# A change to a kernel

A Trainium2 kernel in raw Bass. Each change is traced through the code before it is run; then its result is given, and at the end why.

## The inputs

From the reference program:

~~~python
D_MODEL = 1024
BATCH = 1
SEQ = 256
DEPTH = 2
EPS = 1e-5
HEAD_DIM = 64
SSD_HEADS = 8
SSD_WIDTH = SSD_HEADS * HEAD_DIM
SSD_GROUPS = 2
SSD_STATE = 128
SSD_CHUNK = 128
CONV_K = 4
XBC_WIDTH = SSD_WIDTH + 2 * SSD_GROUPS * SSD_STATE
MOBA_HEADS = 4
MOBA_WIDTH = MOBA_HEADS * HEAD_DIM
MOBA_BLOCK = 256
MOBA_TOPK = 3
MOBA_QBLOCK = 64
SWA_HEADS = 4
SWA_KV_HEADS = 2
SWA_WIDTH = SWA_HEADS * HEAD_DIM
SWA_KV_WIDTH = SWA_KV_HEADS * HEAD_DIM
SWA_WINDOW = 128
SWA_BLOCK = 128
MIX_WIDTH = SSD_WIDTH + MOBA_WIDTH + SWA_WIDTH
N_IN = SSD_WIDTH + XBC_WIDTH + SSD_HEADS + 3 * MOBA_WIDTH + SWA_WIDTH + 2 * SWA_KV_WIDTH
PEER_HEADS = 8
PEER_TOPK = 16
PEER_NKEYS = 128
PEER_EXPERTS = PEER_NKEYS * PEER_NKEYS
PEER_DKEY = 256
PEER_HALF = PEER_DKEY // 2
PEER_CHUNK = 128
NSA_HEADS = 8
NSA_HEAD_DIM = 64
NSA_KV_HEADS = 2
NSA_GROUP = NSA_HEADS // NSA_KV_HEADS
NSA_WIDTH = NSA_HEADS * NSA_HEAD_DIM
KV_WIDTH = NSA_KV_HEADS * NSA_HEAD_DIM
CMP_LEN = 32
CMP_STRIDE = 16
def setup_inputs(seed=0):
    out = dict(first_inputs(seed))
    for name, value in second_inputs(seed + 1).items():
        if name != "x":
            out[name + "_2"] = value
    return out
def setup_inputs(seed=0):
    import zlib
    import numpy as np
    out = dict(_drawn_inputs(seed))
    spreads = {}
    factors = {'norm2_g': 2.884,
     'conv_b': 4.935,
     'ssd_norm_g': 3.953,
     'moba_norm_g': 4.514,
     'swa_sinks': 3.444,
     'swa_norm_g': 4.372,
     'ffn1_pre_g_2': 2.911,
     'ffn1_post_g_2': 3.714,
     'nsa_out_g_2': 3.427,
     'ret_gn_g_2': 6.096,
     'mix_post_g_2': 3.098,
     'xa_pre_g_2': 3.483,
     'xa_post_g_2': 3.343,
     'ffn2_pre_g_2': 5.3,
     'ffn2_post_g_2': 7.359}
    for name, (base, spread) in spreads.items():
        noise = np.random.default_rng([zlib.crc32(name.encode()), seed]).standard_normal(out[name].shape)
        drawn = base * np.exp(spread * noise) if base else spread * noise
        out[name] = __import__('jax').numpy.asarray(drawn.astype(out[name].dtype))
    for name, factor in factors.items():
        out[name] = (out[name] * factor).astype(out[name].dtype)
    return out
~~~

## The kernel

This version passes the check below. Parts that the changes do not touch are left out, as marked.

~~~python
from contextlib import ExitStack
import concourse.bass as bass
import numpy as np
from concourse import mybir
F32 = mybir.dt.float32
F32R = mybir.dt.float32r
BF16 = mybir.dt.bfloat16
U32 = mybir.dt.uint32
ALU = mybir.AluOpType
ACT = mybir.ActivationFunctionType
AX = mybir.AxisListType
P = 128
DEPTH = 2
D = 1024
T = 256
# ... lines 16 to 24 left out
HD = 64
# ... lines 26 to 32 left out
GROUPS = T // 8
# ... lines 34 to 36 left out
AHEAD = CHOOSE + GROUPS // 4 + 2
# ... lines 38 to 54 left out
C_ID, C_STRICT, C_KEEP, C_CAUS, C_BAND, C_IOTA, C_END = np.cumsum([0, 128, 128, 384, 256, 384, 128]).tolist()
# ... lines 56 to 74 left out
    def fill(self, name, n, bank=None, times=1, parts=0, of=None, last=None, start=0):
# ... lines 76 to 93 left out
def plan_first(before=None):
# ... lines 95 to 141 left out
    p.fill("eT", 2, bank=4)
    p.fill("G", 2, bank=6, times=GROUPS)
# ... lines 144 to 148 left out
    for n, (layer, t, u) in enumerate(expert_order()):
# ... lines 150 to 223 left out
def groups_behind(n):
    return range(max(2 * (n - LEAD) - 1, 0), max(min(2 * (n - LEAD) + 1, GROUPS), 0))
# ... lines 226 to 230 left out
class At:
# ... lines 232 to 235 left out
    def bank(self, name, i=0):
        return self.ps[:, self.plan.fills[name, i][0], :]
# ... lines 238 to 243 left out
    def filled(self, name, i=0, it=0):
        if (name, i) in self.plan.last_part:
            return self.part(self.plan, self.l, *self.plan.last_part[name, i]).done()
        b, _, n = self.plan.fills[name, i]
        return self.bf[b], self.l * self.plan.fill_count[b] + it + (self.plan.fill_base[b] + n + 1)
# ... lines 249 to 253 left out
    def empty_sem(self, name, i=0):
        return self.be[self.plan.fills[name, i][0]]
# ... lines 256 to 296 left out
def column(ap, n):
    a = ap.shape[1]
    return ap.rearrange("p (a o) -> p a o", o=1).broadcast_to([ap.shape[0], a, n])
def row(ap, n):
    a = ap.shape[1]
    return ap.rearrange("p (o a) -> p o a", o=1).broadcast_to([ap.shape[0], n, a])
def two_mixers_and_peer_then_nsa_retention_memory(nc, a, out, gates_dram, mem_dram, ada_dram):
    firsts = [plan_first()]
    firsts.append(plan_first(firsts[0]))
    second = plan_second(firsts[1])
    ctx = ExitStack()
    with ctx:
# ... lines 309 to 316 left out
        scr_at = -(-nc.sbuf_base // 32) * 32
        scr = sb("scr", 6144)
# ... lines 319 to 347 left out
        def S(name):
            if name not in signals:
                signals[name] = sem(name)
            return signals[name]
        def expert_part(l, it, n):
            return Part(it + (firsts[l].turn_base + firsts[l].turns - TURNS), n, piece_sems)
        def part(plan, l, name, i, after=0):
# ... lines 355 to 364 left out
        iota = cst[:, C_IOTA:C_IOTA + P]
        def view(buf, at_, n, pat=None, **kw):
            v = buf[:, at_:at_ + n]
            return v.rearrange(pat, **kw) if pat else v
# ... lines 369 to 380 left out
        xs = view(scr, 0, 1024, "p (a n) -> p a n", a=TT)
        xdt = view(scr, 1024, 1024, "p (a n) -> p a n", a=TT)
        Aseg = view(scr, 2048, 768, "p (b n) -> p b n", b=2)
        tmpA = view(work, 0, 1024, "p (b n) -> p b n", b=2)
        tmpX = view(scr, 2048, 2048, "p (a n) -> p a n", a=TT)
        final_g = view(scr, 4864, D)
        hT_all = hT[:, :, :].rearrange("p c t -> p (c t)")
        def ada_bias(c):
            b, at_ = (scr, 0) if c < 4 else (hT_all, 8)
            return b[0:1, (c - at_) * NBLK:(c - at_ + 1) * NBLK]
        late_acc = [view(mod, NBLK * c, NBLK) for c in ADA_BACK]
        def late_sub(s):
            j = s % LATE_BUFS
            return view(*(((scr, 3328), (scr, 3840), (scr, 4352), (scr, 4864), (scr, 5376), (work, 14888),
                           (work, 15400))[j]), NBLK)
        qT = view(work, 0, 4096, "p (c t) -> p c t", c=16)
        sc = view(work, 8192, 4096, "p (g n) -> p g n", g=32)
        sc2 = view(work, 12288, 4096, "p (g n) -> p g n", g=32)
        cand = view(work, 8192, 16 * PCOLS, "p (g n) -> p g n", g=16)
        sc_c = view(work, 12288, 16 * PCOLS, "p (g n) -> p g n", g=16)
        onehot = nc.alloc_sbuf_tensor_at("position_hot", [P, 256, PK], BF16, offset=work_at + 4 * 8192)
        keys = nc.alloc_sbuf_tensor_at("chosen_keys", [P, 16, 2, PK], BF16, offset=scr_at + 4 * 1024)
        V16 = view(scr, 0, 512, "p (g k) -> p g k", g=32)
        I16u = view(scr, 512, 512).bitcast(U32).rearrange("p (g k) -> p g k", g=32)
        Vc = view(scr, 1536, 256, "p (g k) -> p g k", g=16)
        Cu = view(scr, 1792, 256).bitcast(U32).rearrange("p (g k) -> p g k", g=16)
        Cd = view(scr, 3840, 1024).bitcast(U32).rearrange("p (g k) -> p g k", g=4)
        Cf = view(scr, 2048, 1024, "p (g k) -> p g k", g=4)
# ... lines 409 to 417 stand in the diff
        ada_row = [scr[0:1, c:c + NBLK // 2] for c in (512, 5888)]
        def ada_sub(s):
            return view(work, 14336 + NBLK * (s % 4), NBLK)
        gates_in = view(scr, 768, 4096, "p (b g i t) -> p b g i t", b=2, g=16, i=8)
        gact = [view(b, at_ + 1024 * j, 1024, "p (u c t) -> p u c t", u=2, c=2)
                for b, at_, n in ((mod, 2048, 3), (rowp, 0, 3), (work, 0, 14)) for j in range(n)]
        def parts_at(name, shape, at_):
            return nc.alloc_sbuf_tensor_at(name, shape, F32R, offset=at_)
        raw = ring[:, 0:2, :].rearrange("p s (r n) -> p (s r) n", r=2)
        upper = parts_at("weights_upper", [P, 2, PART], ring_at + 4 * 2 * TILE)
        lower = parts_at("weights_lower", [P, 2, PART], ring_at + 4 * 3 * TILE)
        step = (hT_at - mod_at) // (4 * T)
        hT1_span = parts_at("hT1_span", [P, step + KC, T], mod_at)
        hT_up = hT1_span[:, step:step + KC, :]
        hT1 = hT_up, hT1_span[:, 0:KC, :]
        hT1_both = [hT1_span[:, c:c + step + 1:step, :] for c in range(KC)]
# ... lines 434 to 448 left out
        sgate = view(scr, 2048, 1024, "p (b n) -> p b n", b=2)
        sup = view(scr, 3072, 1024, "p (b n) -> p b n", b=2)
# ... lines 451 to 458 left out
        near = [view(b, at_ + 384 * j, 384) for b, at_, n in ((h_all, 0, 5), (work, 9648, 3)) for j in range(n)]
        sel = [view(b, at_ + 384 * j, 384) for b, at_, n in
               ((work, 10800, 3), (work, 1024, 2), (scr, 3072, 2), (work, 14336, 1)) for j in range(n)]
        ro = view(work, 3072, 1024, "p (a n) -> p a n", a=TT)
        Zsum = view(scr, 2048, 960, "p (s j n) -> p s j n", s=2, j=JP)
        retm = view(work, 14832, RH * 384, "p (h n) -> p h n", h=RH)
        memnT = view(scr, 0, 2048, "p (c t) -> p c t", c=KC)
        tmpB = view(scr, 2048, 1024, "p (b n) -> p b n", b=2)
        onsa = view(mod, 0, 1024, "p (a n) -> p a n", a=TT)
        hidc = view(scr, 4096, 512)
        hidcT = view(scr, 4608, 128)
        hidrep = view(scr, 4736, 512, "p (k g n) -> p k g n", k=2, g=2)
        kcT = view(scr, 5248, 32)
        vcbd = view(scr, 5280, 512, "p (g r d) -> p g r d", g=2, r=4)
        cS = view(scr, 5792, 240)
        cPad = view(mod, R2["end"] + 484, 512)
        cPT = view(scr, 4096, 512)
# ... lines 476 to 481 left out
        rS = [view(b, at_ + 384 * j, 384) for b, at_ in ((mod, 0), (scr, 2048)) for j in range(2)]
# ... lines 483 to 493 left out
        def _(sp):
# ... lines 495 to 522 left out
            for l in range(DEPTH):
# ... lines 524 to 530 left out
                def spill(n):
                    for j in range(2):
                        sp.wait_ge(*k.emptied("G", j, 2 * n + 1))
                    sp.dma_start(gates_dram[n], gates_out[n % 2]).then_inc(gates_spilled[n % 2], 16)
                def fetch(n):
                    if n < 2:
                        for b in range(2):
                            sp.wait_ge(gates_spilled[b], l * (16 * GROUPS // 4) + (16 * GROUPS // 4 + 16))
                    else:
                        sp.wait_ge(S("gated"), l * (2 * TURNS) + 4 * (n - 1))
# ... lines 541 to 560 left out
                for n, (layer, t, u) in enumerate(expert_order()):
# ... lines 562 to 571 left out
                    if 0 <= n - LEAD - RAW - 1 < GROUPS // 2:
                        spill(n - LEAD - RAW - 1)
                    if n == LEAD + RAW + GROUPS // 2 + 1:
# ... lines 575 to 582 left out
            for l in range(DEPTH):
                load_raw(second, l, a["parts2"])
# ... lines 585 to 590 left out
        def _(g):
# ... lines 592 to 605 left out
            for l in range(DEPTH):
                g.wait_ge(*part(firsts[l], 0, "wq", 7).lower())
                for n in range(POOLED):
# ... lines 609 to 611 left out
                    g.tensor_tensor(lower[:, p_.r % SPLIT, :], raw[:, p_.r, :],
                                    upper[:, p_.r % SPLIT, :].bitcast(F32), ALU.subtract).then_inc(lower_ready, 1)
        @block.tensor
        def _(pe):
# ... lines 616 to 725 left out
            def by_token_halves(p_, banks, cols, src, chunks, lo_up, signal):
# ... lines 727 to 730 left out
                for t in range(TT):
                    for n in range(2):
                        for j, c in enumerate(chunks):
# ... lines 734 to 737 left out
                    for j, c in enumerate(chunks):
# ... lines 739 to 817 left out
            for l in range(DEPTH):
# ... lines 819 to 826 left out
                for i, c_ in enumerate(ADA_FRONT if l == 0 else ()):
# ... lines 828 to 830 left out
                    for c in range(ADA_DVE, KC):
                        mm(k.bank("ada", i), cT[:, c:c + 1].broadcast_to([P, P]), w[:, c, :], start=(c == ADA_DVE),
# ... lines 833 to 953 left out
                def first_layer(n, t, u):
# ... lines 955 to 957 left out
                    else:
                        second = ("Ux1", t) if u else ("Ux0", 0, t - AHEAD)
                        pe.wait_ge(*k.free(*second))
                        doubled(expert_part(l, 0, n), (k.bank("U", u), k.bank(*second[:2])), hT1, hT1_both)
                def ada_rows(n):
                    for tile in range(ADA_TILES if l + 1 < DEPTH else 0):
                        if ada_sub_step(KC * tile + KC - 1) + 2 == n:
                            pe.wait_ge(*k.free("row", tile))
                            pe.wait_ge(S("ada_used"), KC * tile + KC)
                            mm(k.bank("row", tile)[0:1, :], ones[:, 0:1], ada_acc[tile % 2], start=True, stop=True,
                               skip_group_check=True).then_inc(k.fill_sem("row", tile), 1)
                order = expert_order()
                for n in range(LEAD):
                    first_layer(n, *order[n][1:])
                pe.wait_ge(S("chosen"), l + 1)
                for i in range(2):
                    pe.wait_ge(*k.free("eT", i))
                    for j in range(4 - 2 * i):
                        m = nc.tensor.transpose(k.bank("eT", i)[:, j * P:(j + 1) * P],
# ... lines 977 to 988 stand in the diff
                    for i in groups_behind(n):
                        gate_group(i)
                for i in range(4):
                    pe.wait_ge(*k.free("acc", i))
                    mm(k.bank("acc", i), zeros, cst[:, 0:NBLK], start=True, stop=False, skip_group_check=True)
                def last_piece(up, lo):
                    for t_ in range(TT):
                        for src, w in ((hid_lo, up), (hid_up, up), (hid_up, lo)):
                            for c in range(2):
                                for dh in range(2):
                                    m = mm(k.bank("acc", 2 * t_ + dh), src[:, 1, c, t_ * P:(t_ + 1) * P],
                                           w[:, c, dh * NBLK:(dh + 1) * NBLK], start=False, stop=False,
                                           skip_group_check=True)
                            if t_ == TT - 1 and src is hid_up and w is up:
                                m.then_inc(upper_used, 1)
                        if t_ == TT - 1:
# ... lines 1005 to 1008 left out
                def second_layer(n, t, u):
# ... lines 1010 to 1020 left out
                    pe.wait_ge(S("gated"), l * (2 * TURNS) + t * 2 + (u + 1))
# ... lines 1022 to 1034 left out
            for l in range(DEPTH):
                k = at(second, l)
# ... lines 1037 to 1102 left out
                for i in range(4):
                    s = i // 2
                    p_ = part(second, l, "cw1", i)
# ... lines 1106 to 1221 left out
        def _(act):
# ... lines 1223 to 1234 left out
            def take(k, name, i, dst, func=ACT.Copy, src=None, **kw):
                act.wait_ge(*k.filled(name, i))
                f(dst, k.bank(name, i) if src is None else src, func, **kw).then_inc(k.empty_sem(name, i), 1)
# ... lines 1238 to 1254 left out
            def upper_tokens(k, name, signal, banks=range(4), to=hT_up):
                for i in banks:
                    act.wait_ge(*k.filled(name, i))
# ... lines 1258 to 1260 left out
            act.dma_start(scr[0:1, 0:4 * NBLK], a["ada_b"][0:1, 0:4 * NBLK]).then_inc(S("mod_bias"), 16)
# ... lines 1262 to 1266 left out
            def row1_in(l, c0=0):
                act.dma_start(rowp[:, c0:], a["row1"][l:l + 1, c0:].broadcast_to([P, R1["end"] - c0]))\
# ... lines 1269 to 1271 left out
            def mod_back(c0, c1):
                for b in range(2):
                    act.wait_ge(ada_kept[b], 16 * (c1 * D // NBLK))
                act.dma_start(mod[:, c0 * D:c1 * D], ada_dram[0:1, c0 * D:c1 * D].broadcast_to([P, (c1 - c0) * D]))\
                    .then_inc(S("mod_in"), 16)
            act.dma_start(rowp[:, 0:D], a["row1"][0:1, 0:D].broadcast_to([P, D])).then_inc(S("n1_in"), 16)
# ... lines 1278 to 1285 left out
            for l in range(DEPTH):
# ... lines 1287 to 1290 left out
                for i, c_ in enumerate(ADA_FRONT if l == 0 else ()):
                    if i == len(ADA_FRONT) - 1:
                        upper_tokens(k, "hT", "upper1", (0, 1))
                    take(k, "ada", i, mod[:, c_ * NBLK:(c_ + 1) * NBLK])
# ... lines 1295 to 1297 left out
                def late_take(*tiles):
                    for j in tiles if l == 0 else ():
                        c = ADA_BACK[j]
                        take(k, "late", j, mod[:, c * NBLK:(c + 1) * NBLK])
# ... lines 1302 to 1315 left out
                for i in range(4):
                    if i:
                        ahead("xbc", i)
                    take(k, "xbc", i, xpad[:, 2 * i:2 * i + 2, 3:259])
# ... lines 1320 to 1339 left out
                take(k, "mq", 0, mqk[:, 0:2, :], scale=HD ** -0.5)
                take(k, "mq", 1, mqk[:, 2:4, :])
                late_take(0, 1)
                if l == 0:
                    for i in range(4):
                        take(k, "mT", i, mem_t[:, 2 * i:2 * i + 2, :])
# ... lines 1346 to 1350 left out
                def decays(i):
                    for j in (i, i + 1):
                        take(k, "seg", j, Ldec[:, j, :], ACT.Exp, src=k.bank("seg", j)[:, 0:384])
                decays(0)
                ahead("sq", 0)
                take(k, "sq", 0, sqk[:, 0:2, :], scale=HD ** -0.5)
                decays(2)
                ahead("sq", 1)
                take(k, "sq", 1, sqk[:, 2:4, :])
# ... lines 1360 to 1364 left out
                for t in range(TT):
                    take(k, "z", t, zs[:, t, :], ACT.Silu)
                for i in range(ATT_H):
                    take(k, "mPT", i, mP[:, i, :], src=k.bank("mPT", i)[:, 0:384])
                decays(6)
                for i in range(ATT_H):
                    take(k, "sPT", i, sP[:, i, :], src=k.bank("sPT", i)[:, 0:384])
# ... lines 1372 to 1384 left out
                for i in range(8):
                    ahead("wq", i)
                    for e in range(2):
                        act.wait_ge(*k.filled("wq", 2 * i + e))
# ... lines 1389 to 1393 left out
                for i in range(8):
                    g_ = 16 * (i % 2) + 4 * (i // 2)
                    take(k, "s", i, sc[:, g_:g_ + 4, :])
                late_take(4, 5)
                def gelu(n, t, u):
                    act.wait_ge(*expert_part(l, 0, n).done())
                    if t >= AHEAD:
                        act.wait_ge(S("gated"), l * (2 * TURNS) + (2 * (t - AHEAD) + 2))
                    mine = gact[t % AHEAD][:, u, :, :]
                    if t < AHEAD or l == 0:
                        f(mine, k.bank("U", u), ACT.Gelu).then_inc(k.empty_sem("U", u), 1)
# ... lines 1405 to 1413 left out
                def gates(i):
                    n = i // 2
                    act.wait_ge(gates_spilled[n % 2], l * (16 * GROUPS // 4) + (16 * (n // 2) + 16))
                    for j in range(2):
                        act.wait_ge(*k.filled("G", j, i))
                        f(gates_out[n % 2][:, :, 8 * (i % 2) + 4 * j:8 * (i % 2) + 4 * j + 4],
                          k.bank("G", j).rearrange("p (t i) -> p i t", t=4), ACT.Copy)\
                            .then_inc(k.empty_sem("G", j), 1)
                def ada_take(tile):
                    act.wait_ge(*k.filled("row", tile))
# ... lines 1424 to 1428 left out
                    m.then_inc(k.empty_sem("row", tile), 1)
                for n, (layer, t, u) in enumerate(expert_order()):
# ... lines 1431 to 1434 left out
                    if l + 1 < DEPTH:
# ... lines 1436 to 1440 left out
                        if n == 112:
                            act.wait_ge(S("gated"), 2 * (AHEAD + 3))
                            mod_back(2, 5)
                        if n == 118:
                            act.wait_ge(S("gated"), 2 * (AHEAD + 6))
# ... lines 1446 to 1455 left out
                    if n == 2 * AHEAD:
# ... lines 1457 to 1459 left out
                        else:
                            act.dma_start(final_g, a["final_g"].rearrange("(o n) -> o n", o=1).broadcast_to([P, D]))\
# ... lines 1462 to 1473 left out
            act.wait_ge(S("gated"), DEPTH * 2 * TURNS)
            def rows(l, name, n, signal):
                act.dma_start(mod[:, R2[name]:R2[name] + n],
                              a["row2"][bass.ds(l, 1), R2[name]:R2[name] + n].broadcast_to([P, n]))\
                    .then_inc(S(signal), 16)
            upper_part(part(second, 0, "f1gu", 0))
# ... lines 1480 to 1489 left out
            for t in range(TT):
# ... lines 1491 to 1493 left out
                if t == 0:
                    upper_part(part(second, 0, "f1gu", 1))
# ... lines 1496 to 1499 left out
            for l in range(DEPTH):
                k = at(second, l)
                def upper_gains(name, g0):
                    for i in range(4):
                        act.wait_ge(*k.filled(name, i))
# ... lines 1505 to 1509 left out
                def ahead(name, first_, n=1):
                    parts_ahead(second, l, name, first_, n)
                def first_halves_of(name, dst, i, signal, **kw):
                    for e in range(2):
                        act.wait_ge(*k.filled(name, 2 * i + e))
                        act.sem_inc(S("held"), 1)
                        m = f(dst[:, 2 * i + e, :], k.bank(name, 2 * i + e)[:, 0:T], ACT.Copy, **kw)
                    m.then_inc(S(signal), 1)
                def after(n, name, i, factor):
# ... lines 1519 to 1523 left out
                    else:
                        act.wait_ge(*k.filled(name, i))
# ... lines 1526 to 1530 left out
                def ffn(name, n):
# ... lines 1532 to 1543 left out
                    for i in range(0, FC, 2):
                        j = i // 2
                        past = n // 3 * (FC // 2) + j
                        def first_halves(dst, part_):
                            for e in range(2):
                                act.wait_ge(*k.filled(name + "gu", 2 * part_ + e))
                                act.sem_inc(S("held"), 1)
                                m = f(dst[:, e * T:(e + 1) * T], k.bank(name + "gu", 2 * part_ + e)[:, 0:T], ACT.Copy)
# ... lines 1552 to 1566 left out
                    if name == "f2" and l + 1 < DEPTH:
                        upper_part(part(second, l + 1, "f1gu", 0))
# ... lines 1569 to 1572 left out
                    elif l + 1 < DEPTH:
                        upper_part(part(second, l + 1, "f1gu", 1))
# ... lines 1575 to 1578 left out
                for i in range(2):
                    ahead("nin", i)
                    take(k, "nin", i, qn[:, 2 * i:2 * i + 2, :], scale=HD ** -0.5)
                ahead("nin", 2, 2)
                for i in range(4, 6):
                    c = 2 * (i % 2)
                    ahead("nin", i)
                    take(k, "nin", i, kk[:, c:c + 2, :])
                ahead("nsv", 0, 2)
                for t in range(TT):
                    act.wait_ge(*k.filled("nsv", t))
                    act.sem_inc(S("held"), 1)
                    f(stat(152 + 24 * t, 24), k.bank("nsv", t)[:, 256:280], ACT.Sigmoid)
                for t in range(TT):
                    f(vt2[:, t, 0:256], k.bank("nsv", t)[:, 0:256], ACT.Copy).then_inc(k.empty_sem("nsv", t), 1)
                softmax_exp(near, NSA_H, 40, 56, "wmax", l + 1, "wexp")
                for i in range(2):
                    ahead("ret", i)
                    take(k, "ret", i, qr[:, 2 * i:2 * i + 2, :])
                softmax_exp(sel, NSA_H, 88, 104, "lmax", l + 1, "lexp")
                for i in range(2):
                    ahead("ret", 2 + i)
                    take(k, "ret", 2 + i, kr[:, 2 * i:2 * i + 2, :])
                ahead("rv", 0, 2)
                for i in range(NSA_H):
                    take(k, "wPT", i, near[i], src=k.bank("wPT", i)[:, 0:384])
                ahead("cw1", 0, 4)
                act.wait_ge(*k.filled("hid"))
                f(hidc[0:30, :], k.bank("hid")[0:30, :], ACT.Silu).then_inc(k.empty_sem("hid"), 1)
                for i in range(NSA_H):
                    take(k, "lPT", i, sel[i], src=k.bank("lPT", i)[:, 0:384])
# ... lines 1610 to 1613 left out
                act.wait_ge(*k.filled("lO", 1))
# ... lines 1615 to 1619 left out
                for t in range(TT):
                    take(k, "rg", t, gr[:, t, :], ACT.Silu)
# ... lines 1622 to 1643 left out
                for i in range(4):
                    if i % 2 == 0:
                        ahead("xv", i, 2)
                    take(k, "xv", i, vx[:, i % 2, (i // 2) * NBLK:(i // 2 + 1) * NBLK])
# ... lines 1648 to 1652 left out
                for i in range(XH):
# ... lines 1654 to 1658 left out
                    m.then_inc(k.empty_sem("xS", i), 1)
                for i in range(XH):
                    take(k, "xPT", i, PTx[:, i, :])
# ... lines 1662 to 1675 left out
        def _(v):
            def mean_squares(parts, n):
                for j, (src, junk) in enumerate(parts):
# ... lines 1679 to 1686 left out
            def take(k, name, i, dst, src=None, scale=1.0):
                v.wait_ge(*k.filled(name, i))
                v.tensor_scalar(dst, k.bank(name, i) if src is None else src, scale, None, ALU.mult)\
                    .then_inc(k.empty_sem(name, i), 1)
            def masked_max(k, name, i, bias, dst, heads, top):
                v.wait_ge(*k.filled(name, i))
                v.sem_inc(S("held"), 1)
                for t in range(TT):
                    c = slice(0, P) if t == 0 else slice(P, 3 * P)
                    j = top + t * heads + i
                    m = v.tensor_tensor_reduce(out=dst[:, c], in0=k.bank(name, i)[:, c], in1=bias[:, c],
                                               scale=1.0, scalar=LOWEST, op0=ALU.add, op1=ALU.max,
                                               accum_out=st[:, j:j + 1])
                m.then_inc(k.empty_sem(name, i), 1)
            def lower_part(p_):
# ... lines 1702 to 1704 left out
                v.tensor_tensor(lower[:, s, :], raw[:, p_.r, :], upper[:, s, :].bitcast(F32), ALU.subtract)\
# ... lines 1706 to 1710 left out
            def lower_tokens(k, name, lower_, signal, before, banks=range(4), upper_=hT_up):
                for n, i in enumerate(banks):
                    v.wait_ge(S(signal), before + (n + 1))
                    v.tensor_tensor(lower_[:, 2 * i:2 * i + 2, :].rearrange("p c t -> p (c t)"), k.bank(name, i),
                                    upper_[:, 2 * i:2 * i + 2, :].bitcast(F32).rearrange("p c t -> p (c t)"),
                                    ALU.subtract).then_inc(k.empty_sem(name, i), 1)
# ... lines 1717 to 1722 left out
            for l in range(DEPTH):
# ... lines 1724 to 1745 left out
                for i, c_ in enumerate(ADA_FRONT if l == 0 else ()):
# ... lines 1747 to 1809 left out
                for tap in range(1, 4):
# ... lines 1811 to 1818 left out
                    if tap == 1:
                        ahead("wint", 0)
                        ahead("wint", 1)
                        for t in range(TT):
                            take(k, "wint", t, vt[:, t, :], src=k.bank("wint", t)[:, 0:392])
# ... lines 1824 to 1830 left out
                    elif tap == 2:
# ... lines 1832 to 1834 left out
                        v.tensor_scalar(eq, y, 1.0, None, ALU.is_equal)
# ... lines 1836 to 1854 left out
                def seg_in(i):
                    if i >= 2:
                        v.wait_ge(*k.filled("seg", i - 2))
# ... lines 1858 to 1882 left out
                for t in range(TT):
                    v.wait_ge(*k.filled("xs", t))
                    v.tensor_tensor(xdt[:, t, :].rearrange("p (h d) -> p h d", d=HD),
                                    k.bank("xs", t).rearrange("p (h d) -> p h d", d=HD),
                                    column(stat(136 + 8 * t, 8), HD), ALU.mult)
                    v.tensor_tensor(xs[:, t, :].rearrange("p (h d) -> p h d", d=HD),
                                    k.bank("xs", t).rearrange("p (h d) -> p h d", d=HD),
                                    column(rowp[:, R1["dsk"]:R1["dsk"] + 8], HD), ALU.mult)\
                        .then_inc(k.empty_sem("xs", t), 1)
                for g_ in range(2):
                    v.wait_ge(*k.filled("cb", g_))
                    v.tensor_tensor(cbm[:, g_, :], k.bank("cb", g_)[:, 0:384], keep, ALU.mult)\
                        .then_inc(k.empty_sem("cb", g_), 1)
# ... lines 1896 to 1901 left out
                v.tensor_tensor(halves(224, 4), sink, halves(200, 4), ALU.subtract)
# ... lines 1903 to 1922 left out
                for name, c0, rc in (("mO", 512, 232), ("sO", 768, 240)):
                    v.wait_ge(*k.filled(name))
                    for t in range(TT):
                        m = v.tensor_tensor(h[:, t, c0:c0 + 256].rearrange("p (h d) -> p h d", d=HD),
                                            k.bank(name)[:, t * T:(t + 1) * T].rearrange("p (h d) -> p h d", d=HD),
                                            column(stat(rc + 4 * t, 4), HD), ALU.mult)
                    m.then_inc(k.empty_sem(name), 1)
                v.drain()
                parts = [(t, c0, 256, g0) for c0, g0 in ((512, R1["moba"]), (768, R1["swa"])) for t in range(TT)]
                mean_squares([(h[:, t, c0:c0 + n], tmpA[:, j // 2, (j % 2) * n:(j % 2 + 1) * n])
                              for j, (t, c0, n, _) in enumerate(parts)], [256] * 4)
                rstd("one", 2 * l + 1, EPS1)
                for j, (t, c0, n, g0) in enumerate(parts):
# ... lines 1936 to 1938 left out
                for t in range(TT):
                    v.wait_ge(*k.filled("y", t))
                    v.tensor_tensor(h[:, t, 0:SSD_W], k.bank("y", t), xs[:, t, :], ALU.add)\
                        .then_inc(k.empty_sem("y", t), 1)
# ... lines 1943 to 1964 left out
                for nb in range(2):
                    c = slice(nb * NBLK, (nb + 1) * NBLK)
                    for t in range(TT):
                        if nb == 1 and t == 0:
                            v.wait_ge(S("early1"), l + 1)
                        else:
                            v.wait_ge(*k.filled("wout", 2 * nb + t))
                        v.tensor_tensor(tmpA[:, t, :], k.bank("wout", 2 * nb + t), mod[:, 2 * D:3 * D][:, c], ALU.mult)\
                            .then_inc(k.empty_sem("wout", 2 * nb + t), 1)
# ... lines 1974 to 1985 left out
                for i in range(8):
# ... lines 1987 to 1990 left out
                    for e in range(2):
                        v.tensor_tensor(qT[:, 2 * i + e, :], k.bank("wq", 2 * i + e)[:, T:2 * T], qT[:, 2 * i + e, :],
                                        ALU.add).then_inc(k.empty_sem("wq", 2 * i + e), 1)
# ... lines 1994 to 2016 left out
                for a0, a1, n, at_ in ((0, PROWS, PK, 0), (PROWS, PK, 4, PROWS * PK)):
                    shape = [P, 16, a1 - a0, n]
                    v.tensor_tensor(cand[:, :, at_:at_ + (a1 - a0) * n].rearrange("p g (a b) -> p g a b", b=n),
                                    pair[:, :, 0, a0:a1].rearrange("p g (a o) -> p g a o", o=1).broadcast_to(shape),
                                    pair[:, :, 1, 0:n].rearrange("p g (o b) -> p g o b", o=1).broadcast_to(shape),
# ... lines 2022 to 2025 left out
                v.tensor_tensor(gate, Vc[:, :, :], Vc[:, :, 0:1].broadcast_to([P, 16, PK]), ALU.subtract)\
# ... lines 2027 to 2029 left out
                for j, (op, n) in enumerate(((ALU.logical_shift_right, 4), (ALU.bitwise_and, 15),
# ... lines 2031 to 2038 left out
                v.scalar_tensor_tensor(out=Cf[:, 2, :], in0=Cf[:, 2, :], scalar=float(PROWS - PROWS * PK // 4),
                                       in1=Cf[:, 0, :], op0=ALU.add, op1=ALU.subtract)
                v.tensor_tensor(Cf[:, 3, :], Cf[:, 3, :], Cf[:, 1, :], ALU.subtract)
# ... lines 2042 to 2045 left out
                for e in range(2):
                    n = POOLED + 1 + 4 * e
                    v.drain()
                    v.tensor_tensor(onehot[:, :, :], column(Cf[:, e, :], PK), row(iota[:, 0:PK], 256), ALU.is_equal)
                    lower_part(expert_part(l, 0, n))
                    v.drain()
                    o = onehot[:, :, :].rearrange("p (g k) j -> p g k j", g=16)
                    v.tensor_tensor(o, o, keys[:, :, e, :].rearrange("p g (o j) -> p g o j", o=1)
                                    .broadcast_to([P, 16, PK, PK]), ALU.mult)
                    lower_part(expert_part(l, 0, n + 1))
                    v.drain()
                    v.tensor_reduce(E3[:, e, :], onehot[:, :, :], AX.X, ALU.add)
                    for i in range(n + 2, n + 4 - e):
                        lower_part(expert_part(l, 0, i))
                v.wait_ge(S("gexp"), l + 1)
                v.tensor_reduce(stat(248, 16), gate, AX.X, ALU.add)
                v.drain()
                v.reciprocal(stat(248, 16), stat(248, 16))
                v.drain()
# ... lines 2065 to 2083 stand in the diff
                    if t < AHEAD or l == 0:
                        v.wait_ge(*k.emptied("U", u, t))
                    else:
                        v.wait_ge(S("gelu"), 2 * (t - AHEAD) + u + 1)
                    i0 = 4 * (t % 2) + 2 * u
                    def tokens(ap):
                        return ap.rearrange("p c (g t) -> p c g t", t=16)
                    g_ = gates_in[:, t // 2 % 2, :, i0:i0 + 2, :].rearrange("p g c t -> p c g t")
                    act_ = tokens(gact[t % AHEAD][:, u, :, :])
                    v.tensor_tensor(tokens(hid_up[:, u, :, :]), act_, g_, ALU.mult)
                    v.tensor_tensor(act_, act_, g_, ALU.mult)
                    v.drain()
                    v.tensor_tensor(hid_lo[:, u, :, :], gact[t % AHEAD][:, u, :, :], hid_up[:, u, :, :].bitcast(F32),
                                    ALU.subtract).then_inc(S("gated"), 1)
                def ada_piece(s):
                    tile, i = divmod(s, KC)
                    acc = ada_acc[tile % 2]
                    if i == 0:
                        if tile >= 2:
                            v.wait_ge(*k.filled("row", tile - 2))
                        v.wait_ge(S("ada_bias_in"), 16 * tile + 16)
                        v.sem_inc(S("held"), 1)
                    v.wait_ge(ada_landed[s % 4], 16 * (s // 4) + 16)
                    v.drain()
                    v.scalar_tensor_tensor(out=acc, in0=ada_sub(s), scalar=cT[:, i:i + 1],
                                           in1=acc if i else ada_bias_row, op0=ALU.mult, op1=ALU.add)\
                        .then_inc(S("ada_used"), 1)
                def halves_added(t, u):
                    v.wait_ge(S("hidden_first"), 2 * (t - AHEAD) + u + 1)
                    mine = gact[t % AHEAD][:, u, :, :]
                    second = ("Ux1", t) if u else ("Ux0", 0)
                    v.tensor_tensor(mine[:, 0, :], k.bank("U", u)[:, T:2 * T], mine[:, 0, :], ALU.add)\
                        .then_inc(k.empty_sem("U", u), 1)
# ... lines 2117 to 2123 stand in the diff
                        continue
                    if layer == 1 and t + 1 < TURNS:
                        v.wait_ge(*expert_part(l, 0, n).done())
                        gate_hidden(t + 1, u)
                    if n + SPLIT < EXPERTS:
                        lower_part(expert_part(l, 0, n + SPLIT))
                    elif l + 1 < DEPTH and n + 1 < EXPERTS:
                        lower_part(part(firsts[l + 1], 0, "xbc", n + SPLIT - EXPERTS))
# ... lines 2132 to 2138 stand in the diff
                        for s in range(ADA_SUBS):
                            if ada_sub_step(s) == n:
                                ada_piece(s)
                        if n == 122:
                            v.wait_ge(S("mod_in"), 32)
                            v.wait_ge(S("par1_in"), 32)
                            v.sem_inc(S("held"), 1)
                            v.scalar_tensor_tensor(out=mod[:, D:2 * D], in0=mod[:, D:2 * D], scalar=1.0,
                                                   in1=rowp[:, R1["n1"]:R1["n1"] + D], op0=ALU.add, op1=ALU.mult)
                    if n == 2 * AHEAD - 2:
                        gate_hidden(0, 0)
                        gate_hidden(0, 1)
                if l:
                    lower_part(part(second, 0, "f1gu", 0))
                    v.wait_ge(S("mod_in"), 48)
                for t in range(TT):
                    for nb in range(2):
                        i = 2 * t + nb
                        v.wait_ge(*k.filled("acc", i))
                        v.tensor_tensor(tmpX[:, t, nb * NBLK:(nb + 1) * NBLK], k.bank("acc", i),
                                        mod[:, 5 * D + nb * NBLK:5 * D + (nb + 1) * NBLK], ALU.mult)\
                            .then_inc(k.empty_sem("acc", i), 1)
# ... lines 2161 to 2170 left out
            for l in range(DEPTH):
                k = at(second, l)
                def ahead(name, first_, n=1):
                    parts_ahead(second, l, name, first_, n)
                def lower_next(name, i):
                    lower_part(part(second, l, name, i))
# ... lines 2177 to 2183 left out
                def gained(n, name, g0, nb, tokens=range(TT)):
                    c = slice(nb * NBLK, (nb + 1) * NBLK)
                    for t in tokens:
# ... lines 2187 to 2189 left out
                        if nb == 0:
                            m.then_inc(k.empty_sem(name, t), 1)
# ... lines 2192 to 2201 left out
                def post_norm(n, name, g0, next_part=None):
                    for t in range(TT):
                        gained(n, name, g0, 1, (t,))
                        reciprocal_of(t, 4 * n + 3 + t).then_inc(k.empty_sem(name, 2 + t), 1)
# ... lines 2206 to 2218 left out
                def second_halves(name, dst, i, signal, scale=1.0):
                    v.wait_ge(S(signal), l * 4 + (i + 1))
                    v.sem_inc(S("held"), 1)
                    for e in range(2):
                        d_ = dst[:, 2 * i + e, :]
                        v.scalar_tensor_tensor(out=d_, in0=k.bank(name, 2 * i + e)[:, T:2 * T], scalar=scale, in1=d_,
                                               op0=ALU.mult, op1=ALU.add).then_inc(k.empty_sem(name, 2 * i + e), 1)
                def gains(name, g0, value):
                    for i in range(4):
                        v.wait_ge(S("upper_gain"), value + (i + 1))
                        v.sem_inc(S("held"), 1)
                        for c in (2 * i, 2 * i + 1):
                            m = v.scalar_tensor_tensor(out=hT2[1][:, c, :],
# ... lines 2232 to 2234 left out
                                                       op1=ALU.subtract)
                        m.then_inc(k.empty_sem(name, i), 1)
                def ffn(name, n):
# ... lines 2238 to 2250 left out
                    def halves_added(dst, i):
                        for e in range(2):
# ... lines 2253 to 2255 left out
                            d_ = dst[:, e * T:(e + 1) * T]
                            v.tensor_tensor(d_, k.bank(name + "gu", 2 * i + e)[:, T:2 * T], d_, ALU.add)\
                                .then_inc(k.empty_sem(name + "gu", 2 * i + e), 1)
                    for i in range(0, FC, 2):
# ... lines 2260 to 2262 left out
                        if i == 0:
                            v.wait_ge(*k.filled(name + "R"))
                            v.tensor_copy(rstd_row, k.bank(name + "R")[:, 0:T]).then_inc(k.empty_sem(name + "R"), 1)
# ... lines 2266 to 2277 left out
                        v.tensor_tensor(hid2[1][:, i:i + 2, :].rearrange("p c t -> p (c t)"), gate_,
                                        hid2[0][:, i:i + 2, :].bitcast(F32).rearrange("p c t -> p (c t)"),
                                        ALU.subtract).then_inc(S("hidden"), 1)
# ... lines 2281 to 2296 left out
                for s in range(2):
                    i = 2 + s
                    ahead("nin", i)
                    v.wait_ge(*k.filled("nin", i))
                    b = k.bank("nin", i).rearrange("p (g t) -> p g t", g=2)
                    v.tensor_copy(Z[0:HD, 2 * s:2 * s + 2, :], b[0:HD])
                    v.tensor_copy(Z[HD:P, 2 * s:2 * s + 2, 0:T - 1], b[HD:P, :, 1:T]).then_inc(k.empty_sem("nin", i), 1)
# ... lines 2304 to 2317 left out
                v.tensor_tensor(Zp2[1][:, :, :, :], Zsum, Zp2[0][:, :, :, :].bitcast(F32), ALU.subtract)\
                    .then_inc(S("zp"), 1)
                def maxima(name, dst, top, signal):
                    for i in range(NSA_H):
                        masked_max(k, name, i, alibi[:, i, :], dst[i], NSA_H, top)
# ... lines 2323 to 2332 left out
                def combine(name, br):
                    for t in range(TT):
                        v.wait_ge(*k.filled(name, t))
                        src = k.bank(name, t).rearrange("p (h d) -> p h d", d=HD)
                        fa = column(fac[:, br, t * NSA_H:(t + 1) * NSA_H], HD)
                        if br == 2:
                            dst = onsa[:, t, :].rearrange("p (h d) -> p h d", d=HD)
                            v.tensor_tensor(dst, src, fa, ALU.mult).then_inc(k.empty_sem(name, t), 1)
                        else:
                            v.tensor_tensor(tmpB[:, t, :].rearrange("p (h d) -> p h d", d=HD), src, fa, ALU.mult)\
                                .then_inc(k.empty_sem(name, t), 1)
# ... lines 2344 to 2350 left out
                for i in range(RH):
                    v.wait_ge(*k.filled("rS", i))
                    v.tensor_tensor(rS[i], k.bank("rS", i)[:, 0:384], retm[:, i, :], ALU.mult)\
                        .then_inc(k.empty_sem("rS", i), 1)
                ahead("rv", 0, 2)
                for t in range(TT):
                    take(k, "rv", t, vr[:, t, :])
# ... lines 2358 to 2361 left out
                for t in range(TT):
                    v.wait_ge(*k.filled("rO", t))
                    v.tensor_copy(ro[:, t, :], k.bank("rO", t)).then_inc(k.empty_sem("rO", t), 1)
# ... lines 2365 to 2371 left out
                for t in range(TT):
                    v.tensor_tensor(roh[t], roh[t], column(stat(248 + 4 * t, 4), P), ALU.subtract)
# ... lines 2374 to 2388 left out
                v.wait_ge(*k.filled("hidT"))
# ... lines 2390 to 2395 left out
                m.then_inc(k.empty_sem("hidT"), 1)
                v.wait_ge(*k.filled("kc"))
# ... lines 2398 to 2402 left out
                m.then_inc(k.empty_sem("kc"), 1)
                ahead("rg", 0)
                v.wait_ge(S("ret_rstd"), l + 1)
                for t in range(TT):
                    v.tensor_tensor(roh[t], roh[t], column(stat(264 + 4 * t, 4), P), ALU.mult)
# ... lines 2408 to 2413 left out
                for c in range(KC):
                    m = v.scalar_tensor_tensor(out=memT2[1][:, c, :], in0=memnT[:, c, :],
                                               scalar=colp[:, K2["mem"] + c:K2["mem"] + c + 1],
                                               in1=memT2[0][:, c, :].bitcast(F32), op0=ALU.mult, op1=ALU.subtract)
# ... lines 2418 to 2422 left out
                v.wait_ge(*k.filled("cS"))
                v.tensor_tensor(cS, k.bank("cS")[:, 0:240], cb3, ALU.add).then_inc(k.empty_sem("cS"), 1)
# ... lines 2425 to 2427 left out
                v.tensor_tensor(c3, c3, column(stat(120, 16), NCMP), ALU.subtract).then_inc(S("cmax"), 1)
# ... lines 2429 to 2440 left out
                v.tensor_tensor(cPad.rearrange("p (r n) -> p r n", n=32)[:, :, 0:NCMP], c3,
                                column(stat(136, 16), NCMP), ALU.mult).then_inc(S("cprob"), 1)
                v.wait_ge(*k.filled("cPT"))
                v.tensor_copy(cPT[:, :], k.bank("cPT")).then_inc(k.empty_sem("cPT"), 1)
# ... lines 2445 to 2470 left out
                for i in range(XH):
                    v.wait_ge(*k.filled("xS", i))
# ... lines 2473 to 2529 left out
def weight_tiles(w, rows=D):
    kk, n = w.shape
# ... lines 2532 to 2537 left out
def t_tiles(w):
    kk, n = w.shape
# ... lines 2540 to 2545 left out
def kernel(**inputs):
# ... lines 2547 to 2594 left out
    aps = {n: nc.dram_tensor("in_" + n, v.shape, F32, kind="ExternalInput").ap() for n, v in arrays.items()}
# ... lines 2596 to 2602 left out
~~~

## The check

Each version is built for the chip and then run in the instruction-level simulator with its race detector on. The run must end, and the outputs must be finite and agree with the reference within bounds. A version can fail by a data race, a semaphore race, a deadlock, NaN or inf, wrong values, a read of memory that it has not written, or a refusal by the build. The simulator fills memory that was never written with NaN and refuses most reads of bytes that still belong to an earlier tile. The race detector takes semaphore waits and drains, with what follows from them, as order. Queue order serves between TensorE's matmuls and transposes, except in the row-tile case below; on another engine it does not order a compute instruction's write after an earlier compute instruction's read, whatever the distance. It also counts as data races, when nothing orders them, two engines on one PSUM bank and 32-partition quadrant, reads included; two matmuls from different row tiles of one tiling mode into one bank and quadrant; and two Pool instructions in which different Q7 cores both read or both write the same 16 partitions, the cores being counted from each operand's start partition. A wait on an engine's compute instruction covers its earlier compute instructions. Most reads of SBUF or PSUM bytes last written under another tensor's name are refused, padding included.

## Change 1, to the kernel above

~~~diff
--- before.py
+++ after.py
@@ -409,9 +409,14 @@
         far = view(scr, 4864, 256)
         E3 = view(scr, 3072, 768, "p (a t) -> p a t", a=3)
         gate = E3[:, 2, :].rearrange("p (g k) -> p g k", k=PK)
-        ET = view(scr, 0, 768, "p (a t) -> p a t", a=3)
-        hotA = view(scr, 768, 2048, "p (b t i) -> p b t i", b=2, t=8)
-        hotB = view(scr, 2816, 2048, "p (b t i) -> p b t i", b=2, t=8)
+        def halves_at(name, shape, at_):
+            return nc.alloc_sbuf_tensor_at(name, shape, BF16, offset=scr_at + 4 * at_)
+        place2 = halves_at("places_twice", [P, GROUPS, 2, 8, 2], 0)
+        iota16 = halves_at("iota_halves", [P, P // 2, 2], 512)
+        hot = halves_at("hot", [P, 2, 2, 8, P], 768)
+        gated = halves_at("gated_hot", [P, 2, 2, 8, P], 2816)
+        gate2 = halves_at("gates_twice", [P, 3, T, 2], 4864)
+        gate_rest = view(scr, 768, 2 * T, "p (a t) -> p a t", a=2)
         gates_out = [view(b, at_, 2048, "p (i t) -> p i t", t=16) for b, at_ in ((h_all, 0), (work, 14336))]
         ada_acc = [view(scr, 4864 + NBLK * j, NBLK) for j in range(2)]
         ada_bias_row = view(scr, 0, NBLK)
@@ -977,12 +982,14 @@
                                                 E3[:, 2 * i + j // 2, (j % 2) * P:(j % 2 + 1) * P], ident)
                     m.then_inc(k.fill_sem("eT", i), 1)
                 def gate_group(i):
+                    b = i % 2
+                    pe.wait_ge(S("hot"), l * GROUPS + (i + 1))
                     for j in range(2):
-                        pe.wait_ge(S("hot"), l * (2 * GROUPS) + (2 * i + j + 1))
                         pe.wait_ge(*k.free("G", j, i))
-                        for t in range(4):
-                            m = mm(k.bank("G", j)[:, t * P:(t + 1) * P], hotA[:, i % 2, 4 * j + t, :],
-                                   hotB[:, i % 2, 4 * j + t, :], start=True, stop=True, skip_group_check=True)
+                        for t in range(4 * j, 4 * j + 4):
+                            for n, w in enumerate((gated[:, b, 0, t, :], gated[:, b, 1, t, :], hot[:, b, 1, t, :])):
+                                m = mm(k.bank("G", j)[:, (t % 4) * P:(t % 4 + 1) * P], hot[:, b, 0, t, :], w,
+                                       start=(n == 0), stop=(n == 2), skip_group_check=True)
                         m.then_inc(k.fill_sem("G", j), 1)
                 for n in range(LEAD, 2 * AHEAD):
                     first_layer(n, *order[n][1:])
@@ -2065,19 +2072,42 @@
                 v.tensor_tensor(gate, gate, column(stat(248, 16), PK), ALU.mult).then_inc(S("chosen"), 1)
                 for n in range(POOLED + 8, LEAD + 1):
                     lower_part(expert_part(l, 0, n))
-                take(k, "eT", 0, ET[:, 0:2, :])
-                take(k, "eT", 1, ET[:, 2, :], src=k.bank("eT", 1)[:, 0:T])
-                v.drain()
-                def hot(i):
+                v.tensor_copy(iota16[:, :, :].rearrange("p i d -> p (i d)"), iota)
+                v.wait_ge(*k.filled("eT", 1))
+                gates_ = k.bank("eT", 1)[:, 0:T]
+                v.tensor_copy(gate2[:, 0, :, :], column(gates_, 2))
+                v.wait_ge(*k.filled("eT", 0))
+                for e in range(2):
+                    m = v.tensor_copy(place2[:, :, e, :, :].rearrange("p g t d -> p g t d"),
+                                      k.bank("eT", 0)[:, e * T:(e + 1) * T].rearrange("p (g t o) -> p g t o", t=8, o=1)
+                                      .broadcast_to([P, GROUPS, 8, 2]))
+                m.then_inc(k.empty_sem("eT", 0), 1)
+                v.tensor_tensor(gate_rest[:, 0, :], gates_, gate2[:, 0, :, 0], ALU.subtract)\
+                    .then_inc(k.empty_sem("eT", 1), 1)
+                v.drain()
+                v.tensor_copy(gate2[:, 1, :, :], column(gate_rest[:, 0, :], 2))
+                v.drain()
+                v.tensor_tensor(gate_rest[:, 1, :], gate_rest[:, 0, :], gate2[:, 1, :, 0], ALU.subtract)
+                v.drain()
+                v.tensor_copy(gate2[:, 2, :, :], column(gate_rest[:, 1, :], 2))
+                v.drain()
+                def hot_group(i):
                     if i >= 2:
                         v.wait_ge(*k.filled("G", 1, i - 2))
-                    for j in range(8):
-                        t = 8 * i + j
-                        v.tensor_scalar(hotA[:, i % 2, j, :], iota, ET[:, 0, t:t + 1], None, ALU.is_equal)
-                        m = v.tensor_scalar(hotB[:, i % 2, j, :], iota, ET[:, 1, t:t + 1], ET[:, 2, t:t + 1],
-                                            ALU.is_equal, ALU.mult)
-                        if j % 4 == 3:
-                            m.then_inc(S("hot"), 1)
+                    b = i % 2
+                    v.tensor_tensor(hot[:, b, :, :, :].rearrange("p e t (i d) -> p (e t) i d", d=2),
+                                    iota16[:, :, :].rearrange("p (o i) d -> p o i d", o=1)
+                                    .broadcast_to([P, 16, P // 2, 2]),
+                                    place2[:, i, :, :, :].rearrange("p e (t o) d -> p (e t) o d", o=1)
+                                    .broadcast_to([P, 16, P // 2, 2]), ALU.is_equal)
+                    v.drain()
+                    second = hot[:, b, 1, :, :].rearrange("p t (i d) -> p t i d", d=2)
+                    for n in range(3):
+                        dst = second if n == 2 else gated[:, b, n, :, :].rearrange("p t (i d) -> p t i d", d=2)
+                        m = v.tensor_tensor(dst, second, gate2[:, n, 8 * i:8 * i + 8, :]
+                                            .rearrange("p (t o) d -> p t o d", o=1)
+                                            .broadcast_to([P, 8, P // 2, 2]), ALU.mult)
+                    m.then_inc(S("hot"), 1)
                 def gate_hidden(t, u):
                     if u == 0 and t % 2 == 0:
                         v.wait_ge(gates_landed[t // 2 % 2], l * (16 * TURNS // 4) + (16 * (t // 4) + 16))
@@ -2117,7 +2147,7 @@
                     v.tensor_tensor(mine[:, 1, :], k.bank(*second)[:, T:2 * T], mine[:, 1, :], ALU.add)\
                         .then_inc(k.empty_sem(*second), 1)
                     v.drain().then_inc(S("hidden_sum"), 1)
-                hot(0)
+                hot_group(0)
                 lower_part(expert_part(l, 0, LEAD + 1))
                 for n, (layer, t, u) in enumerate(expert_order()):
                     if n < LEAD:
@@ -2132,7 +2162,7 @@
                     if l and layer == 0 and t >= AHEAD:
                         halves_added(t, u)
                     for i in groups_behind(n + 1) if n < EXPERTS - 1 else ():
-                        hot(i)
+                        hot_group(i)
                     if l + 1 < DEPTH:
                         if n == 2 * AHEAD - 3:
                             v.memset(ada_bias_row, 0.0).then_inc(S("bias_zero"), 1)
~~~

### Trace

1. The diff, in order.
 - Views: `ET`, `hotA` and `hotB` go. New BF16 tensors are placed over `scr`, in words: `place2` 0..512, `iota16` 512..576, `hot` 768..2816, `gated` 2816..4864, `gate2` 4864..5632. `gate_rest` is an F32 view of `scr` at 768..1280.
 - PE `gate_group`: one wait on `S("hot")` per group, then three BF16 matmuls per token into a 128-column slice of `G` bank j.
 - Vector setup: `eT` is read into `gate2`, `place2` and `gate_rest`, with drains.
 - `hot_group`: one compare over 16 rows, a drain, three products, one increment.
 - Two call sites are renamed.

2. Sizes. `place2` is 32*2*8*2 = 1024 BF16, which is 512 words. `iota16` is 128 BF16, 64 words. `hot` and `gated` are 2*2*8*128 = 4096 BF16, 2048 words each. `gate2` is 3*256*2 = 1536 BF16, 768 words, ending at 5632 of 6144. The new tensors do not overlap. Only `gate_rest` shares words, with `hot[:, 0]` (768..1792). Its last reader is the copy into `gate2[:, 2]`, followed by `v.drain()` before `hot_group(0)`.

3. Old tenants. `iota16` covers part of `I16u`, `place2` covers `V16`, and `gate_rest` covers the rest of `I16u` and the keys (1024..1280). The last printed key read is the multiply in the e=1 trip, and several `v.drain()` calls follow it. `gated[:, 0]` covers E3 (3072..3840), which PE reads for the transposes. Both `eT` fills are waited on before any `hot_group`, which closes that. `gate2` covers `far` and two `late_sub` buffers. The readers of `far` are left out. The late pieces belong to work before the `s` scores.

4. Names. Is anything read under a foreign name? `hot`, `gated`, `place2`, `iota16` and `gate2` are written under those names before they are read. `gate_rest` is written and read as `scr`. Afterwards `gates_in` is filled by DMA, `ada_bias_row` by memset and `final_g` by DMA. The first write to `ada_acc` takes `ada_bias_row` as its `in1`. No stale read is visible.

5. Index check. `eT` 0 holds E3[0] in columns 0..255 and E3[1] in 256..511. For e=0, g=0, t=3 the source column is 3, stored in `place2[:, 0, 0, 3, 0:2]`. For e=1, group 31, t=7 it is 256+255 = 511, which is in range. In `hot_group(5)` the compare gives row e*8+t, with `iota16[i, d]` = 2i+d against that place. `gate2[:, n, 40:48, :]` gives the gates of the same tokens. Each operand has a partition dim and at most three free dims. Broadcasts are sources only. The places and iota are at most 127, exact in BF16.

6. Values. The gate is split into its BF16 rounding, the BF16 rounding of the remainder, and that of the second remainder: about 24 bits. One operand is 0/1, so every product is exact. PE adds the three in fp32. `start=(n == 0)` clears the `has_written` bits of the whole bank, not its data. Token groups run one after another, so no open group loses its bits. This is the PSUM page's rule, and the finished slices keep their data. The values agree closely with the former fp32 result.

7. Semaphore `hot`. There is one increment per group, 32 per layer. PE waits for `l * GROUPS + (i + 1)`: layer 0 group 0 waits 1, group 16 waits 17, group 31 waits 32, and layer 1 group 0 waits 33. The increment sits on the last product, which covers the earlier products and the compare. PE's `G` fills keep their count.

8. Buffer reuse. `hot_group(2)` overwrites slot 0 after `v.wait_ge(*k.filled("G", 1, 0))`. PE signals that after all its group 0 matmuls, j=0 included. Group 31 waits on fill 29 in the same way. No cycle appears: PE needs hot i+1, and Vector needs only group i-2.

9. Does the last compare's read of `place2` race with `v.memset(ada_bias_row, 0.0)`? The drain inside `hot_group(31)` stands after that read. `gate2` is read by the products, and `ada_acc` is written only after the `v.drain()` in `ada_piece`. For layer 1, `final_g` is loaded by ACT at n = 2*AHEAD. By then `gelu` has waited on PE parts issued behind `gate_group(31)`, if the hidden LEAD keeps the order that the old `ET` also needed against the memset. `gates_in` over `hot` is fetched only after all spills, hence after all `G` fills.

10. Product n=2 writes `second` in place, while n=0 and n=1 read it just before with no drain. Is that an unordered write after read? The check does not grant Vector queue order here. `gate_hidden` has the same shape: `hid_up` reads `act_`, then `v.tensor_tensor(act_, act_, g_, ALU.mult)` overwrites it, and it runs under this detector. Identical elements are visited in the same order, and the writer reads each one itself. The doubt is reduced, not removed.

11. Read after write in the setup: `gate2[:, 0]` is written by a copy. Then come the wait on `eT` 0, two `place2` copies, and `gate_rest[:, 0, :]` reads `gate2[:, 0, :, 0]` with no drain. The `eT` 0 wait is on PE work and does not cover that copy. The Trainium skill says the stale read between consecutive Vector ops goes away with one intervening op, and here two stand between. Whether the detector grants that distance is not settled by a printed line. Every later step of the chain, `gate_rest` 0 to `gate2` 1 to `gate_rest` 1 to `gate2` 2, has its own drain.

12. PSUM operands: each Vector op has at most one PSUM tensor, `gates_` or an `eT` slice. `eT` 1 is released by its second and last reader, `eT` 0 by its second copy. ACT and PE do not touch the bank before these increments.

13. Weighing. Layout, indices, counts and numerics hold. The riskiest new access is the read of `gate2[:, 0, :, 0]` by the first `gate_rest` subtraction. The two `place2` copies between write and read are what stands for it. The in-place product comes second. The forecast is a pass, with a data race as the main alternative.

Verdict before the run: it passes the check (chance of passing: 69 in 100).

### Result

The version failed with a data race.

~~~text
RaceCondition: Single-core race (core 0)
READ(gates_twice_55) without proper synchronization with prior op WRITE(gates_twice_55) which is DVE instruction #591, but this READ is only synchronized with DVE instructions through #588.
Prior Instruction I-29994 : DVE TensorCopy wait:S[bank5_filled]>=9 out=[dt.bfloat16@gates_twice_55_set:[[1536, 128], [1, 512]]] in=[dt.float32@ps_set+2560:[[4096, 128], [1, 256], [0, 2]]] 
Current Instruction I-29998 : DVE TensorTensor out=[dt.float32@scr_set+768:[[6144, 128], [1, 256]]] in=[dt.float32@ps_set+2560:[[4096, 128], [1, 256]], dt.bfloat16@gates_twice_55_set:[[1536, 128], [2, 256]]] op=AluOpType.subtract  update:S[bank5_emptied]++1
~~~

## Trying a fix

Step 11 found it: write #591 is the copy into `gate2[:, 0]`, and the subtraction into `gate_rest[:, 0, :]` is synchronized only through #588. The added subtraction needs a drain before it. Step 10's undrained write of `second` after reads is the sibling slip, mended too.

~~~diff
--- before.py
+++ after.py
@@ -2083,4 +2083,5 @@
                                       .broadcast_to([P, GROUPS, 8, 2]))
                 m.then_inc(k.empty_sem("eT", 0), 1)
+                v.drain()
                 v.tensor_tensor(gate_rest[:, 0, :], gates_, gate2[:, 0, :, 0], ALU.subtract)\
                     .then_inc(k.empty_sem("eT", 1), 1)
@@ -2104,4 +2105,6 @@
                     second = hot[:, b, 1, :, :].rearrange("p t (i d) -> p t i d", d=2)
                     for n in range(3):
+                        if n == 2:
+                            v.drain()
                         dst = second if n == 2 else gated[:, b, n, :, :].rearrange("p t (i d) -> p t i d", d=2)
                         m = v.tensor_tensor(dst, second, gate2[:, n, 8 * i:8 * i + 8, :]
~~~

The first drain orders the copy into `gate2[:, 0]` before the subtraction. The second orders both earlier reads of `second` before its overwrite. Neither drain changes a semaphore count, an address or a value, and neither waits on another engine. What remains is a fault hidden behind the first: `gate2` now lies under `final_g` and `ada_acc`, and the order there rests partly on left-out lines. That risk looks moderate to small. Chance of passing: 86 in 100.

The patched version passed the check.

The run confirms that the patched version passes the check; it was not run on a chip. The drain before the subtraction cures the reported fault. Calling step 10's write a "sibling slip" is unproven: `gate_hidden` has the same shape without a drain in the kernel that passes.

## Why change 1 failed

The check takes semaphore waits and drains, with what follows from them, as order, and queue order serves between TensorE's matmuls and transposes, except in the row-tile case; that is the check's own text. Before the change, a `v.drain()` stood between the two `take` calls that filled `ET` and its first read in `hot`.

On a chip, harm is unclear: the Trainium skill's VectorE page reports the stale read gone after one intervening op, which is a measurement, not a guarantee.

The trace in hindsight. Step 11 found the exact pair and left it open: "Whether the detector grants that distance is not settled by a printed line." The check's text settles it. The measured chip effect of an intervening op was weighed as if the detector might accept it. The same step notes that every later link of the chain has its own drain, which marked this one as the exception. Step 13 then ranked the read as the riskiest access and let "The two `place2` copies between write and read" stand for it, which is no ordering line.

Step 9's account of the buffers against `gates_in` and `final_g` leans on lines left out; the patched version's pass agrees with it. The in-place product of steps 10 and 13 was never reported, and the patched version drains before it, so no printed run settles it.

Step 3 says that `gate_rest` covers the rest of `I16u`. It covers words 768..1024 of it, and 576..768 lie under neither `iota16` nor `gate_rest`. That slip has no part in the failure.

To carry over. When a Vector setup chain is written with drains, find for each same-engine read the drain, or the wait on an increment of the write or of a later Vector compute instruction, that follows its write. A wait on another engine's fill that does not itself follow from such an increment, or other Vector ops in between, does not count for this detector.
